# A change to a kernel

A Trainium2 kernel in raw Bass. Each change is traced through the code before it is run; then its result is given, and at the end why.

## The inputs

From the reference program:

~~~python
D_MODEL = 1024
BATCH = 1
SEQ = 1024
DEPTH = 2
CHUNK = 64
Q_BLOCK = 128
HEAD_DIM = 64
EPS = 1e-5
NEG = -1e30
A_HEADS = 4
A_V_DIM = 2 * HEAD_DIM
B_HEADS = 4
B_KV_HEADS = 2
B_GROUP = B_HEADS // B_KV_HEADS
B_WINDOW = 128
B_WIN_CHUNKS = B_WINDOW // CHUNK
C_HEADS = 4
N_ALIBI = A_HEADS + B_HEADS
D_MIX = A_HEADS * A_V_DIM + B_HEADS * HEAD_DIM + C_HEADS * HEAD_DIM
D_FF = 4 * D_MODEL
SPLIT_SIZES = (
    A_HEADS * 2 * HEAD_DIM,
    A_HEADS * 2 * HEAD_DIM,
    A_HEADS * A_V_DIM,
    B_HEADS * HEAD_DIM,
    B_KV_HEADS * HEAD_DIM,
    B_KV_HEADS * HEAD_DIM,
    C_HEADS * HEAD_DIM,
    C_HEADS * HEAD_DIM,
    C_HEADS * HEAD_DIM,
    C_HEADS,
)
D_IN = sum(SPLIT_SIZES)
kernel_name = "hybrid_diff_swa_sink_fox_block"
_drawn_inputs = setup_inputs
def setup_inputs(seed: int = 0) -> dict:
    key = jax.random.key(seed)
    ks = jax.random.split(key, 13)
    nrm = jax.random.normal
    f32 = jnp.float32
    x = nrm(ks[0], (BATCH, SEQ, D_MODEL), f32)
    w_in = nrm(ks[1], (DEPTH, D_MODEL, D_IN), f32) * D_MODEL ** -0.5
    a_lambda = 0.1 * nrm(ks[2], (DEPTH, 4, HEAD_DIM), f32)
    a_subln = 1.0 + 0.02 * nrm(ks[3], (DEPTH, A_V_DIM), f32)
    b_sinks = 0.5 * nrm(ks[4], (DEPTH, B_HEADS), f32)
    c_fbias = 3.0 + 0.5 * nrm(ks[5], (DEPTH, C_HEADS), f32)
    w_out = nrm(ks[6], (DEPTH, D_MIX, D_MODEL), f32) * D_MIX ** -0.5
    g_mix = 1.0 + 0.02 * nrm(ks[7], (DEPTH, D_MODEL), f32)
    g_mlp = 1.0 + 0.02 * nrm(ks[8], (DEPTH, D_MODEL), f32)
    w_up = nrm(ks[9], (DEPTH, D_MODEL, D_FF), f32) * D_MODEL ** -0.5
    w_down = nrm(ks[10], (DEPTH, D_FF, D_MODEL), f32) * D_FF ** -0.5
    g_final = 1.0 + 0.02 * nrm(ks[11], (D_MODEL,), f32)
    return {"x": x, "w_in": w_in, "a_lambda": a_lambda, "a_subln": a_subln, "b_sinks": b_sinks,
            "c_fbias": c_fbias, "w_out": w_out, "g_mix": g_mix, "g_mlp": g_mlp,
            "w_up": w_up, "w_down": w_down, "g_final": g_final}
def setup_inputs(seed=0):
    import zlib
    import numpy as np
    out = dict(_drawn_inputs(seed))
    spreads = {}
    factors = {'a_subln': 4.618, 'b_sinks': 37.517, 'g_final': 23.147, 'c_fbias': 22.976, 'g_mlp': 4.792}
    for name, (base, spread) in spreads.items():
        noise = np.random.default_rng([zlib.crc32(name.encode()), seed]).standard_normal(out[name].shape)
        drawn = base * np.exp(spread * noise) if base else spread * noise
        out[name] = __import__('jax').numpy.asarray(drawn.astype(out[name].dtype))
    for name, factor in factors.items():
        out[name] = (out[name] * factor).astype(out[name].dtype)
    return out
~~~

## The kernel

This version passes the check below. Parts that the changes do not touch are left out, as marked.

~~~python
import math
from contextlib import ExitStack
import numpy as np
import concourse.bass as bass
from concourse import mybir
F32 = mybir.dt.float32
F32R = mybir.dt.float32r
ALU = mybir.AluOpType
ACT = mybir.ActivationFunctionType
AX = mybir.AxisListType
P = 128
BANK = 512
KB = 1024
class Half:
    def __init__(self, index, step, units, slab=None, side=0):
        self.index, self.step, self.units, self.slab, self.side = index, step, units, slab, side
        self.blocks = sum(n for _, _, n in units)
# ... lines 18 to 31 left out
def hybrid_encoder(nc, x, w_in, a_lambda, a_subln, b_sinks, c_fbias, w_out, g_mix, g_mlp,
                   w_up, w_down, g_final, out):
    _, S, D = x.shape
# ... lines 35 to 37 left out
    F = w_up.shape[2]
# ... lines 39 to 75 left out
    NP = (F // P - NPLAIN) // 2
# ... lines 77 to 83 left out
    def slab_of(p, kind):
        return SLABS.index((0 if ORDER[p][0] == "B" and kind != Q else p, kind))
# ... lines 86 to 109 left out
    for t in range(NT + 1):
        mine = []
        if t:
# ... lines 113 to 115 left out
            elif 2 * b <= 4:
# ... lines 117 to 121 left out
        if extra and len(mine) == 2:
# ... lines 123 to 125 left out
            second_half.index = len(halves)
# ... lines 127 to 138 left out
    for h in halves:
        if h.slab is None:
            h.used = used
            used += 1
            same = [o.used + 1 for o in halves[:h.index] if o.slab is None and (o.index - h.index) % 2 == 0]
            h.frees = same[-1] if same else 0
        else:
            mix_ready[h.slab] = h.index + 1
# ... lines 147 to 150 left out
    for t in range(NT):
# ... lines 152 to 154 left out
        for k, (n, s) in enumerate(now):
            if s.turns_v is not None:
                continue
            for _ in range(held - total + -(-total * (k + 1) // len(now))):
# ... lines 159 to 211 left out
    H = S // 2
    PROD = 7
    P1, P5, P6, P2, P7, P3, P4 = range(PROD)
    T1, T2, T3, T4 = range(4)
    C11, C22, C12, C21 = range(4)
    assert NPLAIN == 2 and NP == 15
    KEPT = [P5, P7, P1, P2, P3, P6, P4]
    KORD = [0, 2, 4, 6, 1, 3, 5, 7]
    PHASES = [((P1, 0), (P7, 0)), ((P5, 0), (P6, 0)), ((P3, 0), (P2, 0)),
              ((P1, 1), (P7, 1)), ((P5, 1), (P6, 1)), ((P3, 1), (P2, 1)), ((P4, 0), (P4, 1))]
    NPH = len(PHASES)
    STEPS, UNITS = 4 * NPH, 8 * NPH
    OUTS = 2 * 4 * (NPH - 1) + 4
    FOUR = [[1, 2, 3, 0], [0, 1, 2, 3]]
    def kinds(g):
        return tuple(i for i, _ in PHASES[g // 4])
    LOAD_OF = []
# ... lines 229 to 256 left out
    b_saved = nc.dram_tensor("b_saved", (PROD, F // P // 4, P, 2, H), F32, kind="Internal").ap()
    s_saved = nc.dram_tensor("s_saved", (DEPTH, 2, 4, P, NC, P), F32, kind="Internal").ap()
    with ExitStack() as ctx:
        def sem(name):
            return ctx.enter_context(nc.semaphore(name))
# ... lines 262 to 264 left out
        W_AT, REGION_AT, PT_AT = 0, (20 * KB, 84 * KB), 148 * KB
# ... lines 266 to 304 left out
        b_raw = [place(f"b_raw{r}", [P, 16, H], REGION_AT[r] + 32 * KB) for r in range(2)]
        a_hi, a_lo, t_hi, t_lo, t_raw, c_block, c_pair, s_sum, t2_tile = [], [], [], [], [], [], [], [], []
        for l in range(DEPTH):
# ... lines 308 to 310 left out
            a_hi.append([place(f"a_hi{l}_{i}", [P, NC // 2, P], at[i], F32R) for i in range(PROD)])
            a_lo.append([place(f"a_lo{l}_{i}", [P, NC // 2, P], at[i] + 2 * KB, F32R) for i in range(PROD)])
# ... lines 313 to 319 left out
            s_sum.append([place(f"s_sum{l}_{b}", [P, NC // 2, P], c_at + 32 * KB + 4 * KB * b + 2 * KB) for b in range(3)])
# ... lines 321 to 390 left out
        x_back = [sem(f"x_back{i}") for i in range(NC)]
        gate_log = sem("gate_log")
        cum_ready = sem("cum_ready")
        cum_stored = sem("cum_stored")
        cum_out = sem("cum_out")
        scored = sem("scored")
        scores_read = sem("scores_read")
        max_done = sem("max_done")
        exp_done = sem("exp_done")
        combined = sem("combined")
        inv_ready = sem("inv_ready")
        turned = sem("turned")
        pt_hi_done = sem("pt_hi_done")
        pt_split = sem("pt_split")
        pt_used = sem("pt_used")
        folded = sem("folded")
        unfolded = sem("unfolded")
        o_summed = sem("o_summed")
        o_normed = sem("o_normed")
        o_squared = sem("o_squared")
        o_var = sem("o_var")
        o_rms = sem("o_rms")
        o_inv_done = sem("o_inv_done")
        o_scaled = sem("o_scaled")
        y_ready = sem("y_ready")
        y_turned = sem("y_turned")
        setup_pool = sem("setup_pool")
        setup_dve = sem("setup_dve")
        setup_act = sem("setup_act")
        setup_pe = sem("setup_pe")
        par_loaded = sem("par_loaded")
        bc_loaded = sem("bc_loaded")
        out_done = sem("out_done")
        t_scaled = sem("t_scaled")
        t_made = sem("t_made")
        t_hi_done = sem("t_hi_done")
        t_split = sem("t_split")
        a_loaded = [sem(f"a_loaded{i}") for i in range(2)]
        a_summed = sem("a_summed")
        a_hi_done = sem("a_hi_done")
        a_split = sem("a_split")
        product = sem("product")
        c_copied = sem("c_copied")
        c_read = sem("c_read")
        h_spent = sem("h_spent")
        c_added = sem("c_added")
        u_squared = sem("u_squared")
        ring_stored = [sem(f"ring_stored{i}") for i in range(2)]
        c_stored = {b: sem(f"c_stored{b}") for b in (C11, C22, C21)}
        t13_made = sem("t13_made")
        t2_made = sem("t2_made")
        t4_made = sem("t4_made")
        t13_stored = sem("t13_stored")
        t2_stored = sem("t2_stored")
        t4_stored = sem("t4_stored")
        v_loaded = sem("v_loaded")
        v_made = sem("v_made")
        v_stored = sem("v_stored")
        b_loaded = [sem(f"b_loaded{j}") for j in range(8)]
        b_hi_done = sem("b_hi_done")
        b_split = sem("b_split")
        d_loaded = [sem(f"d_loaded{t}") for t in range(4)]
        d_summed = sem("d_summed")
        d_hi_done = sem("d_hi_done")
        d_split = sem("d_split")
        d_kept = [sem(f"d_kept{m}") for m in range(4)]
        unit_done = sem("unit_done")
        d_added = sem("d_added")
        far_made = sem("far_made")
        block = ctx.enter_context(nc.Block())
        def w_dram(matrix, l):
            return matrix[l].rearrange("(c p) n -> p c n", p=P)
        def w_slot(l, done):
            return (DONE * l + done) % 2
        def bank_of(l, half):
            return (NHALF * l + half.index) % 2
        def pair_bank(n, which):
            if n % 2 == 0:
                return ps[2][:, 0:BANK] if which == "Z" else ps[3][:, 0:BANK] if which == "X" else ps[3][:, BANK:2 * BANK]
            return ps[1][:, 0:BANK] if which == "Z" else ps[0][:, 0:BANK] if which == "X" else ps[0][:, BANK:2 * BANK]
        def products(l, n, i):
            return PROD * (NP * l + n) + i + 1
        def t4_tile(l, n):
            if n == NP - 2:
                return s_sum[l][0][:].rearrange("p c m -> p (c m)")
            return c_block[l][C12 if n == NP - 1 else C21]
        def a_slot(l, n, i):
            return (far_hi, far_lo) if (n, i) == (0, P4) else (a_hi[l][i], a_lo[l][i])
        def free_slot(engine, l, n, i):
            if (n, i) == (0, P4):
                return
            if (n, i) == (1, P4):
                engine.wait_ge(ring_stored[1], 32 * (l + 1))
            elif n:
                engine.wait_ge(product, products(l, n - 1, i))
            elif i == P3:
                engine.wait_ge(ring_stored[0], 32 * (l + 1))
            elif i in (P1, P2):
                engine.wait_ge(slab_done, DONE * l + FFN_DONE + NPLAIN - 1)
            elif i in (P6, P7):
                engine.wait_ge(slab_done, DONE * l + FFN_DONE + NPLAIN)
        def a_source(l, i):
            first, second = slice(0, P), slice(P, 2 * P)
            return {P1: a_raw[:, 0, :, first], P2: a_raw[:, 1, :, first], P4: a_raw[:, 1, :, second],
                    P5: s_sum[l][0][:], P6: s_sum[l][1][:], P7: s_sum[l][2][:], P3: s_sum[l][0][:]}[i]
        def raw_of(g, side):
            name = {P1: "A11", P7: "A21", P5: "A21", P6: "A11", P3: "S2", P2: "A12", P4: "A22b" if side else "A22"}[kinds(g)[side]]
            return LOAD_OF[g][name]
        def loaded_count(l, t, nth):
            return 16 * (TILE_LOADS[t] * l + nth + 1)
        def region_of(l, f):
            return (l + f) % 2
        def out_index(g, side):
            return 2 * g + side if g < STEPS - 4 else 2 * (STEPS - 4) + g - (STEPS - 4)
        def at_slab(half):
            return slice(half.side * BANK, (half.side + 1) * BANK)
        @block.sync
        def _(sp):
# ... lines 509 to 519 left out
            for l in range(DEPTH):
# ... lines 521 to 581 left out
                def kept(i, n):
                    return b_saved[KEPT.index(i), (n + 1) // 2, :, (n + 1) % 2]
                def store_block(n, b):
                    sp.wait_ge(u_squared, (NPLAIN + 4 * NP) * l + NPLAIN + 4 * n + b + 1)
                    sp.dma_start(kept({C11: P1, C22: P3, C21: P2}[b], n), c_block[l][b]).then_inc(c_stored[b], 16)
                both_t = b_saved[0:2].rearrange("i d p n s -> d n p i s")
# ... lines 588 to 611 left out
                def load_d(g, name):
                    t, nth, last = LOAD_OF[g][name]
                    f, m = g // 4, g % 4
                    if last is None:
                        if t == 0:
                            sp.wait_ge(product, products(l, NP - 1, P5))
                        elif t < 3:
                            sp.wait_ge(a_split, products(l, NP - 1, P4))
                        else:
                            sp.wait_ge(c_added, 4 * NP * (l + 1))
                    else:
                        how, at, before = last
                        if how == "sum":
                            sp.wait_ge(d_summed, NSUMS * l + at + 1)
                        else:
                            sp.wait_ge(d_split, UNITS * l + at + 1)
                        if how == "kept":
                            sp.wait_ge(d_kept[before % 4], 16 * (2 * l + (before // 4 >= 3) + 1))
                    group = PHASES[f][1 if name == "A22b" else 0][1]
                    if name == "S2":
                        sp.wait_ge(d_kept[m], 16 * (2 * l + group + 1))
                        src = s_saved[l, group, m]
                    else:
                        half, col = int(name[2]) - 1, (2 * m + int(name[1]) - 1) * P
                        src = down[half, :, NC * group:NC * (group + 1), col:col + P]
                    sp.dma_start(d_raw[t][:], src).then_inc(d_loaded[t], 16)
                def keep_s2(g):
                    t, _, _ = raw_of(g, 1)
                    sp.wait_ge(d_summed, NSUMS * l + SUMS_AT[g] + 2)
                    group = PHASES[g // 4][1][1]
                    sp.dma_start(s_saved[l, group, g % 4], d_raw[t][:]).then_inc(d_kept[g % 4], 16)
                def load_b(f, j):
                    side, k = j // 4, j % 4
                    i, group = PHASES[f][side]
                    at = FOUR[group][k]
                    d = 4 * group + at
                    if f == 0:
                        sp.wait_ge(product, products(l, NP - 1, (P5, P6, P7, P4)[j // 2]))
                    elif f == 1:
                        sp.wait_ge(product, products(l, NP - 1, P4))
                        if j == 0:
                            sp.wait_ge(c_stored[C11], 16 * NP * (l + 1))
                            sp.wait_ge(t13_made, NP * (l + 1))
                            sp.wait_ge(t4_stored, 16 * (NP * (l + 1) - 1))
                        elif j == 1:
                            sp.wait_ge(c_stored[C22], 16 * NP * (l + 1))
                            sp.wait_ge(t2_made, NP * (l + 1))
                        elif j == 2:
                            sp.wait_ge(t4_stored, 16 * NP * (l + 1))
                        elif j == 3:
                            sp.wait_ge(t2_stored, 16 * NP * (l + 1))
                            sp.wait_ge(c_stored[C21], 16 * NP * (l + 1))
                    else:
                        sp.wait_ge(unit_done, UNITS * l + 8 * (f - 2) + 6 + side + 1)
                    stored = {P1: c_stored[C11], P3: c_stored[C22], P2: c_stored[C21], P5: t13_stored, P7: t13_stored,
                              P6: t2_stored, P4: t4_stored}[i]
                    sp.wait_ge(stored, 16 * (NP * l + 2 * d + 1))
                    if d == 0:
                        if i in (P1, P2, P3):
                            sp.wait_ge(ring_stored[0 if i == P1 else 1], 32 * (l + 1))
                        else:
                            sp.wait_ge(v_stored, 64 * (l + 1))
                    at = 2 * j
                    sp.dma_start(b_raw[region_of(l, f)][:, at:at + 2], b_saved[KEPT.index(i), d]).then_inc(b_loaded[j], 16)
                for m in range(min(3, NPLAIN)):
                    load(l, FFN_LOAD + m, halves_of(up[m]))
                load_a(0, 0)
                load_a(0, 1)
                store_ring(0)
                load_a(1, 0)
                load_a(1, 1)
                store_ring(1)
                store_block(0, C11)
                store_block(0, C22)
                for n in range(1, NP - 1):
                    if n == 1:
                        store_t13(0)
                        store_block(0, C21)
                        store_t2(0)
                        load_a(2, 0)
                        load_a(2, 1)
                    else:
                        load_a(n + 1, 1)
                        store_t13(n - 1)
                        store_block(n - 1, C21)
                        store_t2(n - 1)
                    if 2 <= n < 6:
                        load_plain(n - 2, n)
                    store_t4(n - 1)
                    if n + 2 < NP:
                        load_a(n + 2, 0)
                    if 2 <= n < 6:
                        store_plain(n - 2)
                    store_block(n, C11)
                    store_block(n, C22)
                load_d(0, "A21")
                store_t13(NP - 2)
                store_block(NP - 2, C21)
                store_t2(NP - 2)
                store_t4(NP - 2)
                load_b(0, 0)
                load_d(0, "A11")
                load_b(0, 1)
                load_b(0, 2)
                load_b(0, 3)
                load_b(0, 4)
                load_b(0, 5)
                load_d(1, "A11")
                store_block(NP - 1, C11)
# ... lines 721 to 726 stand in the diff
                store_t2(NP - 1)
                store_t4(NP - 1)
                load_b(1, 0)
# ... lines 730 to 736 stand in the diff
                        keep_s2(g + 1)
                    if g + 2 < STEPS:
                        for name in LOAD_OF[g + 2]:
                            load_d(g + 2, name)
                    if f + 2 < NPH and m == 3:
                        load_b(f + 2, 0)
                        load_b(f + 2, 1)
            for i in range(4):
                w = D // 4
                sp.wait_ge(rows_done, sum(1 for c in range(2 * i + 2) if c not in BY_ACT))
                if any(c in BY_ACT for c in range(2 * i + 2)):
                    sp.wait_ge(rows_scaled, sum(1 for c in range(2 * i + 2) if c in BY_ACT))
                sp.dma_start(out_rows[:, :, i * w:(i + 1) * w], rows[:, :, i * w:(i + 1) * w]).then_inc(out_done, 16)
            sp.wait_ge(out_done, 4 * 16)
        @block.gpsimd
        def _(pool):
            pool.memset(par_raw[:], 0.0).then_inc(setup_pool, 1)
            pool.memset(ident_raw[:], 0.0).then_inc(setup_pool, 1)
            pool.memset(causal_raw[:], 0.0).then_inc(setup_pool, 1)
            pool.iota(far[:], [[-1, S]], base=S - P, channel_multiplier=1,
                      allow_small_or_imprecise_dtypes=True).then_inc(setup_pool, 1)
            pool.iota(near[:], [[-1, 2 * P]], base=P, channel_multiplier=1,
                      allow_small_or_imprecise_dtypes=True).then_inc(setup_pool, 1)
            pool.wait_ge(setup_pool, 5)
            pool.affine_select(out=ident_raw[:], in_=ident_raw[:], compare_op=ALU.not_equal, fill=1.0, base=0,
                               pattern=[[-1, P]], channel_multiplier=1).then_inc(setup_pool, 1)
            pool.affine_select(out=causal_raw[:], in_=causal_raw[:], compare_op=ALU.is_ge, fill=NEG, base=0,
                               pattern=[[-1, P]], channel_multiplier=1).then_inc(setup_pool, 1)
            pool.wait_ge(bc_loaded, 32)
            lam4 = lam_raw[:].rearrange("p (a k d) -> p a k d", k=2, d=HD)
            nc.gpsimd.tensor_tensor(lam_prod_place[:].rearrange("p (a d) -> p a d", d=HD), lam4[:, :, 0], lam4[:, :, 1],
                                    ALU.mult).then_inc(setup_pool, 1)
            def norm_squares(n):
                for k in range(NC - (n == 2 * DEPTH - 1)):
                    source = sq_one if n % 2 else ring[k % 2]
                    pool.wait_ge(squared, NC * n + k + 1)
                    if k == 0:
                        if n:
                            pool.wait_ge(ss_done, n)
                        nc.gpsimd.tensor_tensor(sq_sum[:], source[:], ones[:, 0:1].to_broadcast([P, S]),
                                                ALU.mult).then_inc(sq_added, 1)
                    else:
                        pool.wait_ge(sq_added, NC * n + k)
                        nc.gpsimd.tensor_tensor(sq_sum[:], sq_sum[:], source[:], ALU.add).then_inc(sq_added, 1)
            for l in range(DEPTH):
                def low_weights(n):
                    pool.wait_ge(w_hi_done, LOADS * l + n + 1)
                    j = w_slot(l, load_done(n))
                    for c in range(0, NC, 2):
                        low = nc.gpsimd.tensor_tensor(w_lo[:, j, c:c + 2], w_raw[:, c:c + 2], w_hi[:, j, c:c + 2].bitcast(F32),
                                                      ALU.subtract)
                    low.then_inc(w_split, 1)
                def scale_head(n):
                    pool.wait_ge(o_inv_done, 3 * l + (1 if n < 2 else 2))
# ... lines 791 to 818 left out
        def _(act):
# ... lines 820 to 875 left out
            for l in range(DEPTH):
# ... lines 877 to 930 left out
                def half_high(half):
                    act.wait_ge(turned, NHALF * l + half.index + 1)
# ... lines 933 to 962 left out
                for s in slots:
                    if s.ended is not None and s.ended < IN:
                        part_high(s.ended)
                    ahead = s.half and s.half.slab is None and s.step % NQ >= 4
                    if ahead:
# ... lines 968 to 972 left out
                    if s.half and not ahead:
# ... lines 974 to 978 left out
                if slots[-1].summed is not None:
                    finish_o(slots[-1].summed)
                finish_o(NT - 1)
                rms_of_heads(3, 4)
                for half in MIX_LAST:
                    half_high(half)
                h_hi = wide_hi[there]
                for f, c in enumerate(OFIN):
                    act.wait_ge(evacuated, EVACS * l + IN + NPARTIAL + f + 1)
                    prepare(2 * l, f, c, h_hi, 2 * NC * l + NC + c)
                    if c in (4, 5):
                        split_load(l, OUT + c + 3)
                    if c >= 6:
                        split_load(l, FFN_LOAD + c - 6)
                def scale_t(c):
                    A.activation(t_raw[l][:, T3, c], xt[:, c, H:S], ACT.Copy,
                                 scale=param[:, 2 * NC * l + NC + c:2 * NC * l + NC + c + 1]).then_inc(t_scaled, 1)
                def t_high(i):
                    act.wait_ge(t_made, 8 * l + 4 + (T1, T3, T2, T4).index(i) + 1)
                    A.activation(t_hi[l][:, i], t_raw[l][:, i], ACT.Copy).then_inc(t_hi_done, 1)
                def square_ring(m):
                    act.wait_ge(evacuated, EVACS * l + FFN_EVAC + m + 1)
                    A.activation(ring[m % 2][:], ring[m % 2][:], ACT.Square).then_inc(u_squared, 1)
                def square_block(n, b):
                    act.wait_ge(c_added, 4 * (NP * l + n) + b + 1)
                    A.activation(c_block[l][b], c_block[l][b], ACT.Square).then_inc(u_squared, 1)
                def copy_out(n, i):
                    b, bank, sign = {P1: (C11, "X", 1.0), P5: (C22, "Z", -1.0), P6: (C12, "X", 1.0)}[i]
                    act.wait_ge(product, products(l, n, i))
                    if NP * l + n:
                        if b != C12:
                            act.wait_ge(c_stored[b], 16 * (NP * l + n))
                        act.wait_ge(t2_made if b == C22 else t13_made, NP * l + n)
                    if n == 0:
                        act.wait_ge(slab_done, DONE * l + FFN_DONE + NPLAIN)
                    A.activation(c_block[l][b], pair_bank(n, bank), ACT.Copy, scale=sign).then_inc(c_copied, 1)
                def a_high(n, i):
                    free_slot(act, l, n, i)
                    if i in (P1, P2, P4):
                        act.wait_ge(a_loaded[0 if i == P1 else 1], 16 * (NP * l + n + 1))
                    else:
                        act.wait_ge(a_summed, 4 * (NP * l + n) + (P5, P6, P7, P3).index(i) + 1)
                    A.activation(a_slot(l, n, i)[0][:], a_source(l, i), ACT.Copy).then_inc(a_hi_done, 1)
                def d_high(u):
                    g, side = u // 2, u % 2
                    i = kinds(g)[side]
                    t, nth, _ = raw_of(g, side)
                    if u < 3:
                        act.wait_ge(product, products(l, NP - 1, (P6, P4, P7)[u]))
                    else:
                        act.wait_ge(unit_done, UNITS * l + u - 2)
                    if i in (P5, P6, P7, P3):
                        act.wait_ge(d_summed, NSUMS * l + SUMS_AT[g] + (2 if i == P6 else 1))
                    else:
                        act.wait_ge(d_loaded[t], loaded_count(l, t, nth))
                    A.activation(d_hi[u % 3][:], d_raw[t][:], ACT.Copy).then_inc(d_hi_done, 1)
                def b_high(f, j):
                    r = region_of(l, f)
                    act.wait_ge(b_loaded[j], 16 * (NPH * l + f + 1))
                    A.activation(b_hi[r][:, 2 * j:2 * j + 2], b_raw[r][:, 2 * j:2 * j + 2], ACT.Copy).then_inc(b_hi_done, 1)
                def finish(k):
                    c = KORD[k]
                    act.wait_ge(d_added, OUTS * l + (2 * (STEPS - 8) + 2 * (c // 2) + 2 if k < NC // 2
                                                     else 2 * (STEPS - 4) + c // 2 + 1))
                    if k == 0:
                        act.wait_ge(unit_done, UNITS * l + UNITS - 8)
                        act.wait_ge(d_split, UNITS * l + UNITS - 8)
                    if l + 1 < DEPTH:
                        A.activation(wide_hi[there][:, c], xt[:, c], ACT.Copy,
                                     scale=param[:, 2 * NC * (l + 1) + c:2 * NC * (l + 1) + c + 1]).then_inc(h_hi_done, 1)
                    act.wait_ge(sq_added, NC * (2 * l + 1) + k)
                    A.activation(sq_one[:], xt[:, c], ACT.Square).then_inc(squared, 1)
                    if l + 1 < DEPTH:
                        spill(c)
                        return
                    A.activation(y_rows[c][:], xt[:, c], ACT.Copy,
                                 scale=param[:, 2 * DEPTH * NC + c:2 * DEPTH * NC + c + 1]).then_inc(y_ready, 1)
                for c in range(NC // 2):
                    scale_t(c)
                root_mean_square(2 * l)
                a_high(0, P1)
                t_high(T1)
                rms_to_rows(2 * l + 1)
                t_high(T2)
                t_high(T3)
                a_high(0, P5)
                a_high(0, P6)
                a_high(0, P2)
                copy_out(0, P1)
                t_high(T4)
                square_ring(0)
                a_high(0, P7)
                copy_out(0, P5)
                copy_out(0, P6)
                a_high(0, P3)
                a_high(0, P4)
                a_high(1, P1)
                square_ring(1)
                a_high(1, P5)
                square_block(0, C11)
                a_high(1, P6)
                square_block(0, C22)
                square_block(0, C12)
                square_block(0, C21)
                copy_out(1, P1)
                for i in (P2, P7, P3, P4):
                    a_high(1, i)
                for n in range(1, NP - 1):
                    if n > 1:
                        copy_out(n, P1)
                    if n > 1:
                        a_high(n + 1, P1)
                    copy_out(n, P5)
                    copy_out(n, P6)
                    if n == 1:
                        a_high(n + 1, P1)
                    a_high(n + 1, P5)
                    a_high(n + 1, P6)
                    square_block(n, C11)
                    a_high(n + 1, P2)
                    a_high(n + 1, P7)
                    square_block(n, C22)
                    a_high(n + 1, P3)
                    square_block(n, C12)
                    a_high(n + 1, P4)
                    square_block(n, C21)
                copy_out(NP - 1, P1)
                copy_out(NP - 1, P5)
                copy_out(NP - 1, P6)
                d_high(0)
                b_high(0, 0)
                b_high(0, 1)
                square_block(NP - 1, C11)
                b_high(0, 2)
                b_high(0, 3)
# ... lines 1114 to 1122 stand in the diff
                    f, m = g // 4, g % 4
                    if g + 1 < STEPS:
                        d_high(2 * g + 2)
                    if f + 1 < NPH:
                        b_high(f + 1, 2 * m)
                    if g + 1 < STEPS:
                        d_high(2 * g + 3)
                    if f + 1 < NPH:
                        b_high(f + 1, 2 * m + 1)
                        continue
                    for k in ((0, 1), (2, 3, 4), (5,), (6,))[m]:
                        finish(k)
                if l + 1 < DEPTH:
                    split_load(l + 1, 0)
                finish(NC - 1)
                if l + 1 < DEPTH:
                    split_load(l + 1, 1)
            root_mean_square(2 * DEPTH - 1)
            act.wait_ge(rms_inverted, 2 * DEPTH + 1)
            for c in BY_ACT:
                act.wait_ge(y_turned, c + 1)
                for b in range(NQ):
                    e = A.activation(rows[:, b, c * P:(c + 1) * P], ps[FINAL_PS[c % 4]][:, b * P:(b + 1) * P], ACT.Copy,
                                     scale=rms_col[:, b:b + 1])
                e.then_inc(rows_scaled, 1)
        @block.vector
        def _(dve):
            V = nc.vector
            V.memset(ones[:], 1.0)
            V.memset(eps[:], EPS)
            for q, (s_lo, s_hi) in enumerate(SLOPES):
                for j, s in enumerate((s_lo, s_hi)):
                    V.memset(slope[:, 2 * q + j:2 * q + j + 1], s)
                    V.memset(neg_slope[:, 2 * q + j:2 * q + j + 1], -s)
                    V.memset(q_scale[j * HD:(j + 1) * HD, q:q + 1], HD ** -0.5 / s)
            V.memset(mix_gain[:], 1.0)
            dve.wait_ge(setup_pool, 5)
            for t in (far, near):
                V.scalar_tensor_tensor(out=t[:], in0=t[:], scalar=-1.0, in1=t[:], op0=ALU.mult, op1=ALU.min)
            V.drain()
            for t, w in ((far, S), (near, 2 * P)):
                V.memset(t[0:CHUNK, w - CHUNK:w], NEG)
            V.memset(near[:, 0:CHUNK], NEG)
            V.memset(near[CHUNK:P, CHUNK:P], NEG)
            dve.wait_ge(setup_pe, 1)
            V.tensor_copy(param[:], ps[1][:, 0:64])
            dve.wait_ge(setup_pool, 7)
            V.tensor_copy(ident_r[:], ident_raw[:])
            V.tensor_copy(causal[:], causal_raw[:])
            V.drain()
            def split_load(l, n):
                dve.wait_ge(w_hi_done, LOADS * l + n + 1)
                j = w_slot(l, load_done(n))
                V.tensor_tensor(w_lo[:, j], w_raw[:], w_hi[:, j].bitcast(F32), ALU.subtract).then_inc(w_split, 1)
# ... lines 1177 to 1208 left out
            for l in range(DEPTH):
# ... lines 1210 to 1224 left out
                def part_low(s):
# ... lines 1226 to 1230 left out
                    elif kind == V_:
                        e = V.tensor_tensor(v_parts[:, kv_slot(p), :, 1], ps[3 if s == 3 else 1][:].rearrange("p (b d) -> p b d", d=P),
                                            v_parts[:, kv_slot(p), :, 0].bitcast(F32), ALU.subtract)
                    elif kind == Q:
# ... lines 1235 to 1265 left out
                def biased_max(t, ph):
# ... lines 1267 to 1272 left out
                    before = [h.index + 1 for h in halves if h.step is not None and h.step <= t - 2]
# ... lines 1274 to 1280 left out
                    for j in range(2):
                        if grp == "A":
                            bias = far[:, S - width + key0:S - width + key1]
                        elif grp == "B":
# ... lines 1285 to 1324 left out
                def half_low(half):
                    dve.wait_ge(pt_hi_done, NHALF * l + half.index + 1)
# ... lines 1327 to 1488 left out
                def rectify(n, b):
                    rms = inv_rms[:, H * (b in (C12, C22)):H * (b in (C12, C22)) + H]
                    src = c_block[l][b]
                    if b == C21:
                        dve.wait_ge(product, products(l, n, P4))
                        if NP * l + n:
                            dve.wait_ge(c_stored[C21], 16 * (NP * l + n))
                            dve.wait_ge(t4_stored, 16 * (NP * l + n) - 16 * (n == NP - 1))
                        src = pair_bank(n, "X")
                    V.scalar_tensor_tensor(out=c_block[l][b], in0=src, scalar=0.0, in1=rms, op0=ALU.max,
                                           op1=ALU.mult).then_inc(c_added, 1)
# ... lines 1500 to 1518 left out
                def make_t4(n):
                    dve.wait_ge(u_squared, squared_blocks(n, C21))
                    if n < NP - 2:
                        dve.wait_ge(c_stored[C21], 16 * (NP * l + n + 1))
                    V.drain()
                    V.tensor_tensor(t4_tile(l, n), c_block[l][C21], t2_tile[l][:], ALU.subtract).then_inc(t4_made, 1)
# ... lines 1525 to 1527 left out
                def d_sums(g):
                    def have(name):
                        t, nth, _ = LOAD_OF[g][name]
# ... lines 1531 to 1535 left out
                    elif kinds(g) == (P5, P6):
# ... lines 1537 to 1541 left out
                    elif kinds(g) == (P3, P2):
                        s2, a12 = have("S2"), have("A12")
                        V.tensor_tensor(s2, s2, a12, ALU.subtract).then_inc(d_summed, 1)
                def d_low(u):
                    t, _, _ = raw_of(u // 2, u % 2)
                    dve.wait_ge(d_hi_done, UNITS * l + u + 1)
                    V.tensor_tensor(d_lo[u % 3][:], d_raw[t][:], d_hi[u % 3][:].bitcast(F32), ALU.subtract).then_inc(d_split, 1)
                def b_low(f, j):
                    r, at = region_of(l, f), slice(2 * j, 2 * j + 2)
                    dve.wait_ge(b_hi_done, 8 * NPH * l + 8 * f + j + 1)
                    V.tensor_tensor(b_lo[r][:, at], b_raw[r][:, at], b_hi[r][:, at].bitcast(F32), ALU.subtract).then_inc(b_split, 1)
                def d_add(g, side):
# ... lines 1554 to 1567 left out
                    elif i == P7:
                        e = lower.rearrange("p (t s) -> p t s", t=2)
                        e = V.tensor_tensor(e, e, two, ALU.add)
                    elif i == P5:
                        e = V.tensor_tensor(second, second, two, ALU.subtract)
                    elif i == P6:
                        V.tensor_tensor(lower[:, 0:H], lower[:, 0:H], bank, ALU.add)
                        e = V.tensor_tensor(second, second, two, ALU.add)
                    elif i == P3:
                        e = V.tensor_tensor(upper[:, H:S], upper[:, H:S], bank, ALU.subtract)
                    elif i == P2:
# ... lines 1579 to 1612 left out
                rectify(0, C11)
                a_low(1, P5)
                rectify(0, C22)
                add_block(0, C12)
                V.drain()
                rectify(0, C12)
                rectify(0, C21)
                make_t13(0)
                a_low(1, P6)
                a_low(1, P2)
                make_t2(0)
                sum_a(1, 2)
                V.drain()
                sum_a(1, 3)
                a_low(1, P7)
                a_low(1, P3)
                a_low(1, P4)
                for n in range(1, NP):
                    ahead = n + 1 < NP
                    if n > 1:
                        make_t13(n - 1)
                        make_t2(n - 1)
                    if ahead:
                        a_low(n + 1, P1)
                        if n == 1:
                            add_block(1, C11)
                            add_block(1, C22)
                        sum_a(n + 1, 0)
                        V.drain()
                        sum_a(n + 1, 1)
                        a_low(n + 1, P5)
                    make_t4(n - 1)
                    if n > 1:
                        add_block(n, C11)
                    if ahead:
                        sum_a(n + 1, 2)
                    V.drain()
                    if ahead:
                        sum_a(n + 1, 3)
                    rectify(n, C11)
                    if ahead:
                        a_low(n + 1, P6)
                        a_low(n + 1, P2)
                    if n > 1:
                        add_block(n, C22)
                        V.drain()
                    rectify(n, C22)
                    if 2 <= n < 6:
                        make_plain_t(n - 2)
                    if ahead:
                        a_low(n + 1, P7)
                    else:
                        d_low(0)
                        for j in range(4):
                            b_low(0, j)
                        d_sums(0)
                    add_block(n, C12)
                    V.drain()
# ... lines 1671 to 1681 stand in the diff
                make_t2(NP - 1)
                make_t4(NP - 1)
                b_low(0, 6)
                b_low(0, 7)
                def next_low(k):
                    if l + 1 < DEPTH:
                        c = KORD[k]
                        h_low(2 * NC * (l + 1) + k + 1, wide_hi[there], wide_lo[there], c, 2 * NC * (l + 1) + c)
                for g in range(STEPS):
                    f, m = g // 4, g % 4
                    if g:
                        d_add(g - 1, 1)
                    if g + 1 < STEPS:
                        d_sums(g + 1)
                        d_low(2 * g + 2)
                    d_add(g, 0)
                    if f + 1 < NPH:
                        b_low(f + 1, 2 * m)
                    if g + 1 < STEPS:
                        d_low(2 * g + 3)
                    if f + 1 < NPH:
                        b_low(f + 1, 2 * m + 1)
                        continue
                    for k in ((0, 1), (2, 3, 4), (5,), (6,))[m]:
                        next_low(k)
                    if m == 1 and l + 1 < DEPTH:
                        dve.wait_ge(far_made, l + 1)
                        V.scalar_tensor_tensor(out=far[:], in0=far[:], scalar=-1.0, in1=far[:], op0=ALU.mult, op1=ALU.min)
                        V.drain()
                        V.memset(far[0:CHUNK, S - CHUNK:S], NEG)
                if l + 1 < DEPTH:
                    split_load(l + 1, 0)
                d_add(STEPS - 1, 1)
                V.drain()
                next_low(NC - 1)
                if l + 1 < DEPTH:
                    split_load(l + 1, 1)
            dve.wait_ge(squared, NC * 2 * DEPTH)
            dve.wait_ge(sq_added, NC * 2 * DEPTH - 1)
            V.tensor_tensor(sq_sum[:], sq_sum[:], sq_one[:], ALU.add).then_inc(sq_added, 1)
            invert_rms(2 * DEPTH)
            V.drain()
            for c in range(NC):
                if c in BY_ACT:
                    continue
                dve.wait_ge(y_turned, c + 1)
                V.tensor_tensor(rows[:, :, c * P:(c + 1) * P], ps[FINAL_PS[c % 4]][:].rearrange("p (b d) -> p b d", d=P),
                                rms_col[:].unsqueeze(2).to_broadcast([P, NQ, P]), ALU.mult).then_inc(rows_done, 1)
        @block.tensor
        def _(pe):
            T = nc.tensor
            def turn(src, dst, count, done):
                for b in range(count):
                    tr = T.transpose(dst[:, b * P:(b + 1) * P], src[:, b * P:(b + 1) * P], ident)
                tr.then_inc(done, 1)
# ... lines 1737 to 1764 left out
            for l in range(DEPTH):
# ... lines 1766 to 1774 left out
                def project(s):
# ... lines 1776 to 1778 left out
                    elif EVACS * l + s > 1:
# ... lines 1780 to 1855 left out
                def turn_half(half):
                    if NHALF * l + half.index > 1:
                        pe.wait_ge(pt_split, NHALF * l + half.index - 1)
# ... lines 1859 to 1865 left out
                    elif ORDER[half.step // NQ][0] == "A":
# ... lines 1867 to 1877 left out
                def values(half):
# ... lines 1879 to 1882 left out
                    pe.wait_ge(pt_split, NHALF * l + half.index + 1)
# ... lines 1884 to 2031 left out
                def unit(g, side):
                    f, m, u, o = g // 4, g % 4, 2 * g + side, out_index(g, side)
                    whole = g < STEPS - 4
                    r, z = region_of(l, f), u % 3
# ... lines 2036 to 2042 left out
                    for k in range(4):
                        if m == 0:
                            pe.wait_ge(b_split, 8 * NPH * l + 8 * f + 4 * side + k + 1)
# ... lines 2046 to 2064 left out
            for c in range(NC):
# ... lines 2066 to 2069 left out
                pe.wait_ge(y_ready, KORD.index(c) + 1)
                pe.wait_ge(d_added, OUTS * DEPTH - 2 if c < 2 else OUTS * DEPTH)
                if c >= 4:
                    before = c - 4
                    if before in BY_ACT:
                        pe.wait_ge(rows_scaled, BY_ACT.index(before) + 1)
# ... lines 2076 to 2093 left out
~~~

## The check

Each version is built for the chip and then run in the instruction-level simulator with its race detector on. The run must end, and the outputs must be finite and agree with the reference within bounds. A version can fail by a data race, a semaphore race, a deadlock, NaN or inf, wrong values, a read of memory that it has not written, or a refusal by the build. The simulator fills memory that was never written with NaN and refuses most reads of bytes that still belong to an earlier tile. The race detector takes semaphore waits and drains, with what follows from them, as order. Queue order serves between TensorE's matmuls and transposes, except in the row-tile case below; on another engine it does not order a compute instruction's write after an earlier compute instruction's read, whatever the distance. It also counts as data races, when nothing orders them, two engines on one PSUM bank and 32-partition quadrant, reads included; two matmuls from different row tiles of one tiling mode into one bank and quadrant; and two Pool instructions in which different Q7 cores both read or both write the same 16 partitions, the cores being counted from each operand's start partition. A wait on an engine's compute instruction covers its earlier compute instructions. Most reads of SBUF or PSUM bytes last written under another tensor's name are refused, padding included.

## Change 1, to the kernel above

~~~diff
--- before.py
+++ after.py
@@ -721,6 +721,8 @@
                 store_block(NP - 1, C22)
                 load_b(0, 6)
                 load_b(0, 7)
+                load_b(1, 4)
+                load_b(1, 5)
                 load_d(1, "A21")
                 store_t13(NP - 1)
                 store_block(NP - 1, C21)
@@ -730,7 +732,10 @@
                 load_b(1, 1)
                 for g in range(STEPS):
                     f, m = g // 4, g % 4
-                    if f + 1 < NPH and m < 3:
+                    if f == 0 and m < 2:
+                        load_b(1, 4 * m + 2)
+                        load_b(1, 4 * m + 3)
+                    elif 0 < f < NPH - 1 and m < 3:
                         load_b(f + 1, 2 * m + 2)
                         load_b(f + 1, 2 * m + 3)
                     if g + 1 < STEPS and kinds(g + 1) == (P5, P6):
@@ -1114,9 +1119,9 @@
                 square_block(NP - 1, C22)
                 d_high(1)
                 square_block(NP - 1, C12)
+                square_block(NP - 1, C21)
                 b_high(0, 4)
                 b_high(0, 5)
-                square_block(NP - 1, C21)
                 b_high(0, 6)
                 b_high(0, 7)
                 for g in range(STEPS):
@@ -1671,11 +1676,11 @@
                     rectify(n, C12)
                     if ahead:
                         a_low(n + 1, P3)
-                    else:
+                    rectify(n, C21)
+                    if not ahead:
                         d_low(1)
                         b_low(0, 4)
                         b_low(0, 5)
-                    rectify(n, C21)
                     if ahead:
                         a_low(n + 1, P4)
                 make_t13(NP - 1)
~~~

### Trace

1. The hunks in order.
 - SP, end of the prelude: `load_b(1, 4)` and `load_b(1, 5)` are added after `load_b(0, 7)`, ahead of `load_d(1, "A21")` and `store_t13(NP - 1)`. They touch `b_raw[region_of(l, 1)]` rows 8..11 and `b_loaded[4]`, `b_loaded[5]`.
 - SP, step loop: for f = 0, m = 0 loads j = 2, 3 and m = 1 loads j = 6, 7; m = 2 loads nothing. For f of 1 to 5 the old rule stays.
 - ACT: `square_block(NP - 1, C21)` moves ahead of `b_high(0, 4)` and `b_high(0, 5)`.
 - DVE: `rectify(n, C21)` moves ahead of `d_low(1)`, `b_low(0, 4)`, `b_low(0, 5)` in the last trip.

2. Which j of phase 1 are loaded, and how often? Prelude: 4, 5, then 0, 1. Loop: 2, 3 at g = 0; 6, 7 at g = 1. Each of the eight appears once. For f = 1..5, m = 0..2 gives 2..7, and 0, 1 come from `load_b(f + 2, 0)` at m = 3. At f = 6 nothing is loaded, as under `f + 1 < NPH`. So `b_loaded[j]` still rises 16 per phase, matching `16 * (NPH * l + f + 1)`.

3. What do the early loads wait for? In `load_b(1, 4)`, f = 1, side = 1, k = 0; `PHASES[1][1]` is (P6, 0), so at = FOUR[0][0] = 1 and d = 1. For j = 5, k = 1, at = 2, d = 2. The waits are `product >= products(l, NP - 1, P4)`, with no j branch since j is 4 or 5, and `t2_stored >= 16 * (NP * l + 2 * d + 1)`, so 48 and 80 for l = 0. d = 0 comes at k = 3, j = 7, which stays in the loop.

4. Can SP stall there for ever? `products(l, NP - 1, P4)` is the last product index of the last block: P4 is index 6, so 7 * 15 = 105 for l = 0. Those products need the A operands of n = 14, loaded by `load_a(n + 2, 0)` and `load_a(n + 1, 1)` up to n = 13, earlier on SP. They also need PSUM banks released by DVE and ACT. `copy_out(14, P5)` waits `c_stored[C22] >= 16 * 14` and `t2_made >= 14`; these concern block 13, whose stores precede. `copy_out(14, P1)` and `P6` wait for `c_stored[C11]` of block 13 and `t13_made >= 14`, also done earlier. `rectify(14, C21)` waits `c_stored[C21] >= 224` and `t4_stored >= 16 * 14 - 16 = 208`; both stores are ahead of the prelude's additions.

5. Does P4 of block 14 depend on anything behind these loads on SP? DVE reaches the last block after `a_low(14, P4)`, done in trip n = 13. Within trip 14 DVE's `d_low(0)` needs `d_high(0)`, which needs `load_d(0, "A21")`/A11 loads, ahead on SP; `b_low(0, 0..3)` need b loads 0..3, ahead. `d_sums(0)` needs A21 and A11, ahead. `load_b(0, 6)` and `(0, 7)` already wait for j // 2 = 3, that is `products(l, NP - 1, P4)`. The same threshold was therefore met in the old order at the preceding SP instruction, so the new product wait adds no stall.

6. Is `t2_stored >= 80` possible? `store_t2` through block 13 precedes on SP, so 14 * 16 = 224 are issued. Closed.

7. Are the bytes of region 1, rows 8..11, free? For l = 0, `region_of(0, 1)` is 1: `REGION_AT[1] + 32 KB` is 116 KB. `b_raw` is 16 * 512 * 4 = 32 KB, so each j covers 4 KB; j = 4 is 132..136 KB and j = 5 is 136..140 KB. The special branches name the occupants by j: j = 0 waits for C11 stores, `t13_made`, `t4_stored`; j = 1 for C22 and `t2_made`; j = 2 for `t4_stored`; j = 3 for `t2_stored` and `c_stored[C21]`. The `s_sum` line gives c_at + 32 KB + 4 KB * b + 2 KB. If c_at coincides with REGION_AT + 32 KB, then c_block and t tiles fill j = 0..3 (16 KB), with `c_pair` possibly between, and s_sum at offset 34..44 KB lies past `b_raw`; c_at itself is not printed.

8. Who then sits at offsets 16..24 KB? Possibly `a_raw` or t_raw. The unchanged `load_b` gives j = 4..7 only the product wait, so those bytes must be free by that wait alone for any position of the call. Yet could the old position carry an implicit wait? Between old and new places SP passes `store_t13`, `store_block(NP - 1, C21)`, `store_t2`, `store_t4`, `load_b(1, 0)`, `load_b(1, 1)` and `load_b(1, 2)`, `(1, 3)`, and the g = 0 and g = 1 trips. These hold `u_squared`, `t4_made` and the like.

9. What reads late in block 14? `make_t13`, `make_t2` and `make_t4` read c_block, t2_tile and `t4_tile(l, 14)`, which is `c_block[l][C12]`; `t4_tile(l, 13)` is s_sum[0]. 
 With c_at = REGION_AT those sit in j = 0..3, matching the four special branches, and `s_sum[0..2]` fall at 2, 6, 10 KB of `b_raw`. The placement lines are left out, so no fault is claimed here.

10. Do the ACT and DVE moves deadlock? `rectify(14, C21)` needs the product of P4, which nothing in `d_low(1)` or `b_low(0, 4)` feeds; `square_block(14, C21)` follows `d_high(1)`, and `rectify` sits before `b_low(0, 4)`. No cycle. `c_added`, `u_squared` and `b_split` keep their order.

11. Is `b_loaded[4]` still one DMA at a time? `load_b(0, 4)` adds 16 (l = 0: 0 to 16), and `b_high(0, 4)` waits for `16 * (0 + 0 + 1)` = 16. `load_b(1, 4)` adds another 16. Something on SP must show the first DMA complete before the second is issued. In the old order `load_b(1, 4)` came at g = 1, after `store_t13(NP - 1)`, whose data come from `make_t13(NP - 1)`; on DVE that follows `b_low(0, 4)` and `b_low(0, 5)`, which wait for `b_high`, which waits for `b_loaded[4]` and `[5]`.

12. In the new order the waits between the two issues are: `load_b(0, 5)`, product of P7 and a stored count; `load_d(1, "A11")`, at most a product, `a_split`, `c_added` or d-side wait; `store_block(14, C11)` and `(14, C22)`, `u_squared` for C11 and C22; `load_b(0, 6)`, `(0, 7)`, product of P4 and v_stored or stored counts; and step 3's. ACT squares C11 and C22 before `b_high(0, 4)`, so `u_squared` proves nothing about it, and P4 of block 14 reads no `b_raw`. Nothing shows `load_b(0, 4)` landed.

13. So both DMAs can be in flight on `b_loaded[4]`, and likewise on `b_loaded[5]`. The Trainium skill's DMA page says two DMAs in flight on one semaphore let the later one's engine completions fill the count, and queue order on SP does not order completions. The wait for 16 in `b_high(0, 4)` can then be met by a mixture.

14. Weighing: counts, loop cover and queue order of ACT and DVE hold. The fault met first is the shared semaphore, present on every schedule because no wait orders the increments; stale `b_raw` reads would follow from it. The forecast is a semaphore race.

Verdict before the run: it fails with a semaphore race (chance of passing: 8 in 100).

### Result

The version failed with a semaphore race.

~~~text
SemaphoreRace: Activation (I-3856) waits for semaphore $200 b_loaded4 >= 16, which can be met by SP (I-605) (incremented it to 16) and also by SP (I-624) (incremented it to 32): on hardware the wait may pass after either.
~~~

## Trying a fix

Steps 11 to 13 found this fault: I-605 is `load_b(0, 4)`, I-624 the added `load_b(1, 4)`, and I-3856 the wait of `b_high(0, 4)`. `load_b(1, 6)` and `(1, 7)`, moved up to g = 1, likely slip alike: `load_d(2, ...)` likely waits at most for `d_split` 2, ahead of `b_low(0, 6)`. One wait in the f = 1 branch covers every j.

~~~diff
--- before.py
+++ after.py
@@ -649,4 +649,5 @@
                         sp.wait_ge(product, products(l, NP - 1, (P5, P6, P7, P4)[j // 2]))
                     elif f == 1:
+                        sp.wait_ge(b_loaded[j], 16 * (NPH * l + 1))
                         sp.wait_ge(product, products(l, NP - 1, P4))
                         if j == 0:
~~~

SP now issues a phase 1 load only after `b_loaded[j]` holds 16 * (NPH * l + 1), all that the phase 0 wait counts. The second increment is therefore ordered after the first. The awaited DMA is already issued and needs nothing from SP, so no deadlock arises. The remaining risk is the occupant of `b_raw` rows 8 to 15, whose placement lines are left out; the old stores and waits suggest that the P4 product wait frees them. Chance of passing: 82 in 100.

The patched version passed the check.

The run confirms that the pair on `b_loaded` is now ordered; the patched version was not run on a chip. The patch cures the fault: SP issues each phase 1 load only once the phase 0 load of the same `j` has landed, so these two can no longer be in flight together. A wait on `b_hi_done` in the same branch would also serve, untried. The slip at `load_b(1, 6)` and the occupants of rows 8 to 15 were guesses at left-out lines; no run tested them alone.

## Why change 1 failed

An increment that a wait for at least a count did not count is safe when it is ordered after that wait, or after the increments that the wait counted. Before the change, the `u_squared` wait of `store_block(NP - 1, C21)` gave that order, since ACT squared C21 after `b_high(0, 4)`. Change 1 issues `load_b(1, 4)` ahead of that store, and nothing printed between the two loads orders the second increment after either.

A chip could be harmed too: the Trainium skill's DMA page reports stale data when two DMAs in flight share a semaphore. Not run.

The trace in hindsight. The forecast was right. Steps 11 to 13 decided it.

Step 4 is false in one place: "`copy_out(14, P1)` and `P6` wait for `c_stored[C11]`". `P6` maps to C12, and `if b != C12` skips that wait, leaving `t13_made >= 14`. Step 5 says `d_high(0)` "needs `load_d(0, "A21")`/A11 loads"; unit 0 is P1, whose raw name is A11 alone. Step 8 counts the g = 1 trip as passed before the old place of `load_b(1, 4)`, but that call opens the trip. Step 9 lists `t4_tile(l, 14)` among what is read, but `make_t4` writes it. None of these affects the finding.

Steps 7 to 9 on `c_at` and the part of step 12 on `load_d(1, "A11")` rested on left-out lines; step 11's `store_t13` wait is unprinted too. The patched version keeps the early loads and the moves, so the simulator found no fault in the placement doubt.

To carry over. When a change makes an increment come earlier, take each wait for at least a count that does not count it, and check that the increment is still ordered after that wait or after the increments that the wait counts. Also check whether a reordering in the same change removed such an order.
